# A change to a kernel

A Trainium2 kernel in raw Bass. Each change is traced through the code before it is run; then its result is given, and at the end why.

## The inputs

From the reference program:

~~~python
D_MODEL = 1024
BATCH = 1
SEQ = 512
DEPTH = 1
DEC_BATCH = 8
DEC_SEQ = 4
PAST_LEN = 2048
PAGE_SIZE = 128
DN_HEADS = 8
DN_HEAD_DIM = 128
DN_WIDTH = DN_HEADS * DN_HEAD_DIM
CONV_W = 4
DN_CONV_CH = 3 * DN_WIDTH
DN_CHUNK = 64
NSA_HEADS = 16
NSA_KV_HEADS = 2
NSA_GROUP = NSA_HEADS // NSA_KV_HEADS
NSA_HEAD_DIM = 64
NSA_WIDTH = NSA_HEADS * NSA_HEAD_DIM
NSA_KV_WIDTH = NSA_KV_HEADS * NSA_HEAD_DIM
CMP_BLOCK = 32
CMP_STRIDE = 16
CMP_RATIO = CMP_BLOCK // CMP_STRIDE
SLC_BLOCK = 64
N_SELECT = 16
WINDOW = 512
Q_BLOCK = 64
N_EXPERTS = 64
TOP_K = 6
N_GROUPS = 8
TOPK_GROUPS = 4
D_EXPERT = 256
D_SHARED = 256
ROUTED_SCALE = 2.5
MOE_BLOCK = 128
D_IN_PROJ = 4 * DN_WIDTH + 2 * DN_HEADS + NSA_WIDTH + 6 * NSA_KV_WIDTH + 3 * NSA_HEADS + 2 * D_MODEL
DEEPNORM_ALPHA = (2.0 * DEPTH) ** 0.25
DEEPNORM_BETA = (8.0 * DEPTH) ** -0.25
LN_EPS = 1e-5
RMS_EPS = 1e-6
NEG = -1e30
FORCE_BONUS = 1e6
F32 = jnp.float32
kernel_name = 'hybrid_gdn_nsa_moe_deepnorm_step'
~~~

The reference program's inputs, by name, type and shape:

~~~text
x_prompt: float32 [1, 512, 1024]
x_sample: float32 [8, 4, 1024]
cache_cmp_kv: float32 [1, 160, 128, 2, 2, 64]
cache_slc_kv: float32 [1, 160, 128, 2, 2, 64]
cache_win_kv: float32 [1, 8, 512, 2, 2, 64]
state_delta_S: float32 [1, 8, 8, 128, 128]
state_delta_conv: float32 [1, 8, 3, 3072]
page_table: int32 [8, 16]
w_in: float32 [1, 1024, 8000]
dn_conv_w: float32 [1, 4, 3072]
dn_A_log: float32 [1, 8]
dn_dt_bias: float32 [1, 8]
dn_norm_w: float32 [1, 128]
nsa_cmp_w1: float32 [1, 2, 2048, 64]
nsa_cmp_pos: float32 [1, 2, 32, 64]
nsa_cmp_w2: float32 [1, 2, 64, 64]
w_out: float32 [1, 1024, 1024]
ln1_g: float32 [1, 1024]
ln1_b: float32 [1, 1024]
w_router: float32 [1, 1024, 64]
b_router: float32 [1, 64]
w_exp_gate: float32 [1, 64, 1024, 256]
w_exp_up: float32 [1, 64, 1024, 256]
w_exp_down: float32 [1, 64, 256, 1024]
w_sh_gate: float32 [1, 1024, 256]
w_sh_up: float32 [1, 1024, 256]
w_sh_down: float32 [1, 256, 1024]
ln2_g: float32 [1, 1024]
ln2_b: float32 [1, 1024]
~~~

## The kernel

This version passes the check below. Parts that the changes do not touch are left out, as marked.

~~~python
from contextlib import ExitStack
import numpy as np
import concourse.bass as bass
from concourse import mybir
D = 1024
NP_TOK = 512
NB, NT = 8, 4
NS_TOK = NB * NT
NTOK = NP_TOK + NS_TOK
PAST, PAGE, NPOOL = 2048, 128, 160
NPG = PAST // PAGE
H, DH = 8, 128
CH = 3 * H * DH
QH, KVH, G, HD = 16, 2, 8, 64
# ... lines 15 to 18 left out
P = 128
KD = D // P
NTILE = 5
# ... lines 22 to 27 left out
NCMP_P = 31
NCMP_S = 127
NBLK = 33
TOP_K = 6
ROUTED_SCALE = 2.5
ARENA = 37400
RING = 6
# ... lines 35 to 45 left out
COL_QKV, COL_Z, COL_AB, COL_NQ, COL_KV, COL_NG, COL_MG = 0, 3072, 4096, 4112, 5136, 5904, 5952
KVW = COL_MG - COL_KV
def shape_constants():
# ... lines 49 to 68 left out
    dist = i[:, None] - (m[None, :] - 384)
    c["dist"] = np.where(dist >= 0, dist, 1e32).astype(f)
    tq = np.arange(NP_TOK).reshape(4, P)
    c_end = np.arange(NCMP_S) * 16 + 31
# ... lines 73 to 78 stand in the diff
    rb, rh, rt, rg = row // 64, row // 32 % 2, row // 8 % 4, row % 8
# ... lines 80 to 91 left out
    blk = np.arange(NBLK)
# ... lines 93 to 114 left out
SLOPES = [2.0 ** (-(j + 1) / 2.0) for j in range(QH)]
def build(nc, io):
# ... lines 117 to 119 left out
    AX = mybir.AxisListType
    ctx = ExitStack()
    with ctx:
        def sb(name, shape, dt=fp32):
            return ctx.enter_context(nc.sbuf_tensor(name, shape, dt))
        def sem(name):
            taken.append(nc.alloc_semaphore(name=f"{name}_{stage[0]}"))
            return taken[-1]
# ... lines 128 to 144 left out
        xT = sb("xT", [P, KD, NTOK])
        hT = sb("hT", [P, KD, NTOK])
        kvt = sb("kvt", [P, NTILE, KVW])
        ident = sb("ident", [P, P])
# ... lines 149 to 158 left out
        banks = [ctx.enter_context(nc.psum_tensor(f"bank{i}", [P, 512], fp32)) for i in range(8)]
# ... lines 160 to 172 left out
        b.at = ARENA - RING * D
        wh = [b(KD, P) for _ in range(RING)]
        b.at = 0
# ... lines 176 to 213 left out
        qT = q(8, NTOK)
        mgB = q(8, NTOK)
        otok = q(NTILE, D)
# ... lines 217 to 224 stand in the diff
        keep = q.at
# ... lines 226 to 232 left out
        X = [q(2, 8, 256), otok.rearrange("p t d -> p (t d)")[:, 0:4096].rearrange("p (s j n) -> p s j n", s=2, j=8)]
        Xp = q(2, 8, 64)
        pos_rows = q(P)
# ... lines 236 to 242 stand in the diff
        hp = q(4, 32)
        gk_p = q(2, 32)
        gv_p = q(2, 4, 32)
# ... lines 246 to 265 stand in the diff
        slc_raw = [[v[:, 0:NPG * 256].rearrange("p (t c) -> p t c", c=256) for v in flat],
                   [win_raw[:, 2 * b2:2 * b2 + 2].rearrange("p a t c -> p (a t) c") for b2 in range(2)]]
        KTs = q(2, PAST)
        Ss = q(PAST + NS_TOK)
# ... lines 270 to 275 stand in the diff
        forced = q(NBLK)
# ... lines 277 to 279 left out
        kept = q(4, NBLK)
# ... lines 281 to 287 stand in the diff
        d.at = KD * NTOK
        x1 = d(NTILE, D)
        lnw = d(4, D)
# ... lines 291 to 316 left out
        d.at = keep_d
# ... lines 318 to 328 left out
        d.at = AHEAD
# ... lines 330 to 336 left out
        d.at = keep_d
# ... lines 338 to 351 left out
        cmp_rows = nc.dram_tensor("cmp_rows", (NP_TOK, 256), fp32).ap()
# ... lines 353 to 387 left out
        wh_in = [sem(f"wh_in{i}") for i in range(RING)]
# ... lines 389 to 445 left out
        def _(sp):
            for t, (name, dst) in enumerate((("ident", ident[:, :]), ("tri", tri[:, :]), ("tri_s", tri_s[:, :]),
                                             ("same_s", same_s[:, :]), ("causal_t", causal_t[:, :]),
                                             ("causal_ts", causal_ts[:, :]), ("rows_s", rows_s[:, :]))):
                sp.dma_start(dst, io[name]).then_inc(consts_in, 16)
# ... lines 451 to 458 left out
            for n in range(3):
                cols = slice(n * 256, n * 256 + 256)
                dst = io[("out2", "out3", "out4")[n]][0, 0].rearrange("(t p) s h d -> p t (s h d)", p=P)
                sp.dma_start(dst, kvt[:, 0:4, cols]).then_inc(kv_out, 16)
                rows = kvt[0:NS_TOK, 4, cols]
                if n < 2:
                    dst = io[("out7", "out8")[n]][0].rearrange("b t s h d -> (b t) (s h d)")
# ... lines 466 to 998 left out
        wh_in = [sem(f"wh_in{i}") for i in range(RING)]
        ids_in = sem("ids_in")
        w1_in = sem("w1_in")
        c2_in = sem("c2_in")
# ... lines 1003 to 1007 left out
        q_zeroed = sem("q_zeroed")
# ... lines 1009 to 1013 left out
        pg_banked = sem("pg_banked")
# ... lines 1015 to 1021 left out
        cmpk_saved = sem("cmpk_saved")
# ... lines 1023 to 1050 stand in the diff
        win_in = [sem(f"win_in{n}") for n in range(4)]
# ... lines 1052 to 1071 left out
        of_ready = sem("of_ready")
        page_in = [sem(f"page_in{i}") for i in range(QUADS)]
        def quads_from(i, s, u, kv):
            rows = banks[2 * (i % 2) + s][kv * HD:kv * HD + HD, :]
            return rows.rearrange("p (c u a n) -> p u c a n", c=2, u=2, a=4)[:, u]
        def quads_of(i, s, u, kv):
            b, t = divmod(i - 1, 4)
            dst = Xp[u * HD:u * HD + HD, s] if i == 0 else X[b % 2][u * HD:u * HD + HD, s]
            dst = dst.rearrange("p (a c) (h n) -> p h c a n", c=2, h=2)[:, kv]
# ... lines 1081 to 1084 left out
        def _(sp):
            w = io["w_in"][0].rearrange("(k p) n -> p k n", p=P)
            sp.dma_start(page_all[:, :], io["page_table"].rearrange("(o b) p -> o (b p)", o=1).to_broadcast([P, NB * NPG])).then_inc(ids_in, 16)
            sp.dma_start(page_ids[0:1, :], io["page_table"].rearrange("(o b) p -> o (b p)", o=1)).then_inc(ids_in, 16)
            sp.dma_start(quad_cmp, io["quad_cmp"]).then_inc(ids_in, 16)
            for n in range(16):
                if n == RING:
                    w1 = io["nsa_cmp_w1"][0].rearrange("s (r j u d) e -> s r (u d) j e", r=2, j=8, u=2)
                    for s in range(2):
                        for r in range(2):
                            sp.dma_start(Wx[:, s, :, r * HD:(r + 1) * HD], w1[s, r]).then_inc(w1_in, 16)
                    rows = cmp_rows.rearrange("(n a r) c -> a n (r c)", a=4, r=4)
                    for a in range(4):
# ... lines 1098 to 1123 stand in the diff
                sp.dma_start(dst, io[name]).then_inc(dec_in, 16)
            sp.dma_start(new_bias_s, io["new_bias_s"].rearrange("p (a k) -> p a k", a=4)).then_inc(dec_in, 16)
            win_pool = io["cache_win_kv"][0].rearrange("b (t p) s h d -> b p t (s h d)", p=P)
# ... lines 1127 to 1133 stand in the diff
                sp.dma_start(o_scratch[br + 1, 2 * pair:2 * pair + 2].rearrange("b h t (g d) -> (b h t g) d", g=G), orow).then_inc(od_out, 16)
                if (pair, br) == (3, 1):
                    selected_pages(1, 0)
# ... lines 1137 to 1150 left out
        def _(pe):
# ... lines 1152 to 1158 stand in the diff
                    for k in range(KD):
                        last = mm(banks[2 * (n % 2) + half][:, 0:HALF], wh[blk % RING][:, k, :],
# ... lines 1161 to 1167 stand in the diff
                    pe.wait_ge(pg_saved_a, i - 1)
# ... lines 1169 to 1172 left out
                last.then_inc(pg_banked, 1)
# ... lines 1174 to 1180 left out
            def second_layer(b):
                pe.wait_ge(gelu_done, b + 2)
                pe.wait_ge(cmpk_saved, b + 1)
                pe.wait_ge(cmpv_saved, b + 1)
# ... lines 1185 to 1201 left out
            for s in range(2):
                for j0 in (0, 4):
                    last = first_layer(banks[4][:, s * 64:s * 64 + 64], Xp, s, j0)
            last.then_inc(hid_banked, 1)
# ... lines 1206 to 1213 stand in the diff
            for b in range(NB):
# ... lines 1215 to 1218 left out
                for s in range(2):
                    for j0 in (0, 4):
                        if b + 1 < NB:
                            turn_page(4 * (b + 1) + 2 * s + j0 // 4)
                        last = first_layer(banks[4 + b % 2][:, s * 256:s * 256 + 256], X[b % 2], s, j0)
                last.then_inc(hid_banked, 1)
# ... lines 1225 to 1298 stand in the diff
            last.then_inc(qd_banked, 1)
# ... lines 1300 to 1304 left out
            for job, (pair, br) in enumerate(SAMPLE_JOBS):
                if br < 0:
# ... lines 1307 to 1313 left out
                    tr(banks[1][0:NCMP_S, 0:P], Ss[:, 0:NCMP_S], ident[:, :]).then_inc(ptd_banked, 1)
# ... lines 1315 to 1330 left out
                rows = slc_raw[pair % 2] if br == 0 else [win_raw[:, pair, 0:4], win_raw[:, pair, 4:8]]
# ... lines 1332 to 1362 left out
                for b2 in range(2):
                    half = slice(64 * b2, 64 * b2 + 64)
                    for j in range(ntile):
                        mm(banks[6][half, 0:P], PTs[:, j, half], rows[b2][:, j, P:256], start=(j == 0), stop=False)
                    last = mm(banks[6][half, 0:P], PTs[0:NS_TOK, 16, half], kvt[0:NS_TOK, 4, (br + 1) * 256 + P:(br + 2) * 256],
# ... lines 1368 to 1379 stand in the diff
                    last.then_inc(of_banked, 1)
        @block.scalar
        def _(sc):
            actv = nc.scalar.activation
            step = Steps(sc, act_step)
            for n in range(16):
                sc.wait_ge(prj_banked, n + 1)
                dst = qT[:, n] if n < 8 else mgB[:, n - 8]
# ... lines 1388 to 1393 left out
            actv(gt[0:NS_TOK, 4], kvt[0:NS_TOK, 4, 768:816], ACT.Tanh, scale=0.5).then_inc(gt_tanh, 1)
            def save_quads(i):
                sc.wait_ge(pg_banked, i + 1)
                for u in range(2):
# ... lines 1398 to 1403 stand in the diff
            save_quads(1)
            sc.wait_ge(posr_banked, 2)
            actv(cbias[0:HD], banks[5][0:HD, 0:2], ACT.Copy).then_inc(posr_saved, 1)
            sc.wait_ge(hid_banked, 1)
# ... lines 1408 to 1414 stand in the diff
            last.then_inc(gelu_done, 1)
# ... lines 1416 to 1422 stand in the diff
                        save_quads(4 * (b + 1) + 1 + n)
                sc.wait_ge(hid_banked, b + 2)
                actv(hsh[0:HD, :, 0:NCMP_S], banks[4 + b % 2][HD:P, :].rearrange("p (m n) -> p m n", m=4)[:, :, 1:P], ACT.Copy).then_inc(half_saved, 1)
                sc.wait_ge(hsum_ready, b + 2)
                if b >= 1:
                    sc.wait_ge(cmpo_banked, b + 1)
                    actv(kcT_s[:, b - 1], banks[6][:, 0:NCMP_S], ACT.Copy).then_inc(cmpk_saved, 1)
# ... lines 1430 to 1469 stand in the diff
            ktg = 0
            ptd = 0
            for job, (pair, br) in enumerate(SAMPLE_JOBS):
                nk = (NCMP_S, PAST + NS_TOK, WIN + NS_TOK)[br + 1]
                if br >= 0:
                    ntile = (16, 4)[br]
                    for g in range(2 * ntile // 4):
                        sc.wait_ge(ks_banked, ktg + 1)
                        b2, c0 = divmod(4 * g, ntile)
                        actv(KTs[:, b2, c0 * P:c0 * P + 512], banks[4 + ktg % 2][:, :], ACT.Copy).then_inc(ks_saved, 1)
                        ktg += 1
                sc.wait_ge(sd_max, job + 1)
                actv(Ss[:, 0:nk], Ss[:, 0:nk], ACT.Exp, bias=sst[:, 1:2], accum_out=sst[:, 2:3]).then_inc(sd_sum, 1)
# ... lines 1483 to 1497 left out
        def _(pool):
# ... lines 1499 to 1504 stand in the diff
                    pool.wait_ge(pg_banked, n - QUADS + 2)
                    pool.sem_inc(quad_turns, 1)
                if n == QUADS:
                    step(nc.gpsimd.memset(gv_p[0:HD], 0.0), q_zeroed)
                nc.gpsimd.indirect_dma_start(out=pages[n % QUADS], out_offset=None, in_=cmp_quads,
                                             in_offset=bass.IndirectOffsetOnAxis(ap=quad_i[:, n:n + 1], axis=0),
# ... lines 1511 to 1527 stand in the diff
            V = nc.vector
            dve.wait_ge(ids_in, 48)
# ... lines 1530 to 1538 left out
            def save_quads(i):
                dve.wait_ge(pg_banked, i + 1)
# ... lines 1541 to 1548 left out
            for s in range(2):
                last = V.scalar_tensor_tensor(hp[0:HD, 2 * s:2 * s + 2, 0:NCMP_P],
                                              banks[4][0:HD, s * 64:s * 64 + 64].rearrange("p (m n) -> p m n", m=2)[:, :, 0:NCMP_P],
                                              cbias[0:HD, s:s + 1], hp[0:HD, 2 * s:2 * s + 2, 0:NCMP_P], ALU.add, ALU.add)
            last.then_inc(hsum_ready, 1)
            save_quads(2)
# ... lines 1555 to 1561 stand in the diff
                        save_quads(4 * (b + 1) + 1 + n)
# ... lines 1563 to 1570 left out
                if b >= 1:
                    dve.wait_ge(cmpo_banked, b + 1)
# ... lines 1573 to 1638 stand in the diff
                nk = (NCMP_S, PAST + NS_TOK, WIN + NS_TOK)[br + 1]
# ... lines 1640 to 1642 left out
                else:
                    bias = (slc_bias_s, win_bias_s)[br]
# ... lines 1645 to 1680 left out
# ... lines 1681 to 1690 stand in the diff
                                         mgB[:, ks, t0:t0 + n], ALU.mult))
                    step(V.tensor_tensor(hT[:, ks, t0:t0 + n], hT[:, ks, t0:t0 + n], mgB[:, ks, t0:t0 + n], ALU.add), of_ready)
# ... lines 1693 to 1726 left out
        def _(sp):
            sp.dma_start(x1[:, 0:4, :], io["x_prompt"][0].rearrange("(t p) d -> p t d", p=P)).then_inc(d_in, 16)
            sp.dma_start(x1[0:NS_TOK, 4, :], io["x_sample"].rearrange("b t d -> (b t) d")).then_inc(d_in, 16)
            for n, name in enumerate(("ln1_g", "ln1_b", "ln2_g", "ln2_b")):
                sp.dma_start(lnw[:, n], io[name].to_broadcast([P, D])).then_inc(d_in, 16)
            sp.dma_start(wr, io["w_router"][0].rearrange("(k p) n -> p k n", p=P)).then_inc(r_in, 16)
            sp.dma_start(brow, io["b_router"].to_broadcast([P, NE])).then_inc(r_in, 16)
            sp.dma_start(before8, io["before8"].rearrange("p (a b) -> p a b", a=G)).then_inc(r_in, 16)
# ... lines 1735 to 1749 left out
        def _(pe):
            mm, tr = nc.tensor.matmul, nc.tensor.transpose
# ... lines 1752 to 1812 left out
        def _(sc):
            actv = nc.scalar.activation
            step = Steps(sc, act_step)
            for t in range(NTILE):
# ... lines 1817 to 1819 left out
                actv(lnst[0:n, 3:4], lnst[0:n, 2:3], ACT.Exp, scale=-0.5).then_inc(rstd_ready, 1)
# ... lines 1821 to 1828 left out
            actv(rt[0], rt[0], ACT.Exp, scale=-1.0).then_inc(sc_exp, 1)
# ... lines 1830 to 1837 left out
        def _(dve):
# ... lines 1839 to 1883 left out
            wide = gs.rearrange("p t (o i) -> p t o i", o=1).to_broadcast([P, NTILE, G, G])
# ... lines 1885 to 2169 left out
        def for_each_expert(eng, expert, before=None):
# ... lines 2171 to 2336 left out
def kernel(**inputs):
# ... lines 2338 to 2343 left out
    for name, v in named.items():
        arrays[f"in_{name}"] = v
        io[name] = nc.dram_tensor(f"in_{name}", v.shape, mybir.dt.from_np(v.dtype), kind="ExternalInput").ap()
    for i, shape in enumerate(OUTS):
        io[f"out{i}"] = nc.dram_tensor(f"out_{i}", shape, mybir.dt.float32, kind="ExternalOutput").ap()
# ... lines 2349 to 2351 left out
~~~

## The check

Each version is built for the chip and then run in the instruction-level simulator with its race detector on. The run must end, and the outputs must be finite and agree with the reference within bounds. A version can fail by a data race, a semaphore race, a deadlock, NaN or inf, wrong values, a read of memory that it has not written, or a refusal by the build. The simulator fills memory that was never written with NaN and refuses most reads of bytes that still belong to an earlier tile. The race detector takes semaphore waits and drains, with what follows from them, as order. Queue order serves between TensorE's matmuls and transposes, except in the row-tile case below; on another engine it does not order a compute instruction's write after an earlier compute instruction's read, whatever the distance. It also counts as data races, when nothing orders them, two engines on one PSUM bank and 32-partition quadrant, reads included; two matmuls from different row tiles of one tiling mode into one bank and quadrant; and two Pool instructions in which different Q7 cores both read or both write the same 16 partitions, the cores being counted from each operand's start partition. A wait on an engine's compute instruction covers its earlier compute instructions. Most reads of SBUF or PSUM bytes last written under another tensor's name are refused, padding included.

## Change 1, to the kernel above

~~~diff
--- before.py
+++ after.py
@@ -73,6 +73,7 @@
     ok = c_end[None, None, :NCMP_P] <= tq[:, :, None]
     bias = -slope[None, None, :, None] * (tq[:, :, None, None] - c_end[None, None, None, :NCMP_P]).astype(f)
     bias = np.where(ok[:, :, None, :], bias, NEG)
+    bias = bias.reshape(4, P, KVH, G, NCMP_P).transpose(0, 1, 3, 2, 4).reshape(4, P, QH, NCMP_P)
     c["cmp_bias"] = bias.transpose(1, 0, 2, 3).reshape(P, 4 * QH * NCMP_P).astype(f)
     c["cmp_any"] = ok.any(-1).T.astype(f)
     row = np.arange(P)
@@ -217,8 +218,10 @@
         gt = q(NTILE, QH * 3)
         kcT_s = q(NB, NCMP_S)
         vc_s = q(NB, P)
-        kcT_p = q(2, 32)
-        vc_p = q(P)
+        kcT_p = q(32)
+        vc_p = q(4, HD)
+        kt_at = q.at
+        KT = q(2, NP_TOK)
         knT = q(2, NS_TOK)
         QD = q(NB, 64)
         small = q(64)
@@ -236,7 +239,6 @@
         posT = q(2, 16)
         W2k = q(HD)
         W2v = q(HD)
-        W2kd = q(2, HD)
         hsh = q(4, P)
         hsum = q(4, P)
         gkv = q(4, P)
@@ -246,20 +248,36 @@
         cbias = q(2)
         assert q.at <= ARENA
         q.at = keep
-        dupK = q(4, 4, P)
-        KT = q(4, NP_TOK)
+        hbias = [q(2, NP_TOK) for _ in range(3)]
         dist = q(NP_TOK)
-        hbias = q(2, NP_TOK)
-        sc_p = [q(2, NP_TOK), q(2, NP_TOK)]
-        PT = [q(2, 4, P), q(2, 4, P)]
         cmp_bias = q(4, QH, NCMP_P)
         cmp_any = q(4)
+        sc_p = [q(2, 2, NP_TOK) for _ in range(4)]
         sc_c = q(QH, 32)
-        PcT = q(4, P)
-        qd_rows = q(D)
-        cst = [q(QH), q(QH)]
-        ast = [q(8) for _ in range(4)]
+        PcT = [q(4, P) for _ in range(2)]
+        cst = q(QH)
+        ast = [q(16) for _ in range(4)]
         assert q.at <= ARENA
+        PT = [v[:, 0:4096].rearrange("p (r k j n) -> p r k j n", r=2, k=4, j=2)
+              for v in (otok.rearrange("p t d -> p (t d)"), xT.rearrange("p k n -> p (k n)"))]
+        STEPS = [(t, j) for t in range(4) for j in range(G)]
+        NSTEP, NUNIT = len(STEPS), len(STEPS) // 2
+        def cmp_at(t):
+            return 8 * t - 5 if t else -3
+        FILLS, CMP_FILL, PCT_FILL, P_FILL = [], {}, {}, {}
+        for i in range(-3, NSTEP):
+            for t in range(4):
+                if cmp_at(t) == i:
+                    CMP_FILL[t] = len(FILLS)
+                    FILLS += ["v", "v"]
+                if cmp_at(t) + 3 == i:
+                    PCT_FILL[t] = len(FILLS)
+                    FILLS += ["a"]
+            if i >= 0:
+                P_FILL[i] = len(FILLS)
+                FILLS += ["a"] * (STEPS[i][0] + 1)
+        def unit_gates(t, j):
+            return gt[:, t].rearrange("p (g j b) -> p g j b", g=KVH, b=3)[:, :, j, 1:3]
         q.at = keep
         win_raw = q(4, 8, 256)
         flat = [v.rearrange("p k n -> p (k n)") for v in (xT, qT)]
@@ -270,6 +288,8 @@
         PTs = q(17, P)
         slc_bias_s = q(PAST)
         win_bias_s = q(WIN)
+        assert q.at <= ARENA, q.at
+        q.at = kt_at
         new_bias_s = q(4, NS_TOK)
         cmp_bias_s = q(NCMP_S)
         cover = q(NBLK)
@@ -281,7 +301,7 @@
         sst = q(32)
         orow = q(HD)
         imp = q(NBLK)
-        assert q.at <= ARENA, q.at
+        assert q.at <= kt_at + 2 * NP_TOK, q.at
         odec = slc_raw[1][0][:, 0:12, :].rearrange("p a b -> p (a b)")
         SAMPLE_JOBS = [(pair, br) for pair in range(4) for br in (-1, 1)] + [(pair, 0) for pair in range(4)]
         d = Carve()
@@ -1023,28 +1043,24 @@
         cmpv_saved = sem("cmpv_saved")
         gt_tanh = sem("gt_tanh")
         gt_ready = sem("gt_ready")
-        dup_ready = sem("dup_ready")
+        fac_ready = sem("fac_ready")
+        norm_v = sem("norm_v")
+        norm_p = sem("norm_p")
+        tp_banked = sem("tp_banked")
+        tp_saved_a = sem("tp_saved_a")
+        tp_saved_v = sem("tp_saved_v")
+        pv_banked = sem("pv_banked")
+        mg_ready = sem("mg_ready")
         kt_banked = sem("kt_banked")
         kt_saved = sem("kt_saved")
-        cs_banked = sem("cs_banked")
         cs_max = sem("cs_max")
         cs_exp = sem("cs_exp")
         cs_ready = sem("cs_ready")
-        pct_banked = sem("pct_banked")
-        pct_saved = sem("pct_saved")
-        co_banked = sem("co_banked")
-        co_saved = sem("co_saved")
         hb_ready = sem("hb_ready")
         at_banked = sem("at_banked")
         at_max = sem("at_max")
         at_exp = sem("at_exp")
-        at_tr_banked = sem("at_tr_banked")
-        at_pt_saved = sem("at_pt_saved")
-        at_pt_saved_v = sem("at_pt_saved_v")
-        at_o_banked = sem("at_o_banked")
         at_done = sem("at_done")
-        qr_banked = sem("qr_banked")
-        qr_saved = sem("qr_saved")
         qd_banked = sem("qd_banked")
         qd_ready = sem("qd_ready")
         slc_in = [sem("slc_in0"), sem("slc_in1")]
@@ -1098,26 +1114,30 @@
                         sp.dma_start(page_p[32 * a:32 * a + 32], rows[a]).then_inc(rows_p_in, 16)
                 if n >= RING:
                     sp.wait_ge(prj_banked, n - RING + 1)
-                c0 = COL_NQ + n * P if n < 8 else COL_MG + D + (n - 8) * P
-                sp.dma_start(wh[n % RING], w[:, :, c0:c0 + P]).then_inc(wh_in[n % RING], 16)
+                if n < G:
+                    src = w[:, :, COL_NQ:COL_NQ + D].rearrange("p k (g j d) -> j p k g d", g=KVH, j=G)[n]
+                    for g in range(KVH):
+                        sp.dma_start(wh[n % RING][:, :, g * HD:g * HD + HD], src[:, :, g]).then_inc(wh_in[n % RING], 16)
+                else:
+                    c0 = COL_MG + D + (n - 8) * P
+                    sp.dma_start(wh[n % RING], w[:, :, c0:c0 + P]).then_inc(wh_in[n % RING], 16)
             sp.wait_ge(prj_banked, 16)
             sp.dma_start(pos_rows[0:32], io["nsa_cmp_pos"][0].rearrange("s (m u) d -> (s m) (u d)", u=2)).then_inc(c2_in, 16)
             w2 = io["nsa_cmp_w2"][0]
-            for dst, n in ((W2k[0:HD], 0), (W2v[0:HD], 1), (W2kd[0:HD, 0], 0), (W2kd[0:HD, 1], 0)):
+            for dst, n in ((W2k[0:HD], 0), (W2v[0:HD], 1)):
                 sp.dma_start(dst, w2[n]).then_inc(c2_in, 16)
             slc_pool = io["cache_slc_kv"][0].rearrange("n p s h d -> n p (s h d)")
             def selected_pages(pair, b2):
                 with sp.Fori(0, NPG) as i:
                     page = sp.value_load(page_ids[0:1, bass.ds(i + NPG * (2 * pair + b2), 1)], min_val=0, max_val=NPOOL - 1)
                     sp.dma_start(slc_raw[pair % 2][b2][:, bass.ds(i, 1), :], slc_pool[bass.ds(page, 1)].rearrange("o p c -> p o c")).then_inc(slc_in[pair % 2], 16)
-            sp.wait_ge(ids_in, 48)
-            selected_pages(0, 0)
-            sp.wait_ge(cmpk_saved, 1 + NB)
-            sp.wait_ge(cmpv_saved, 1 + NB)
+            sp.wait_ge(pg_banked, 4 * NB + 1)
             sp.dma_start(dist, io["dist"]).then_inc(att_in, 16)
             sp.dma_start(cmp_bias, io["cmp_bias"].rearrange("p (t h c) -> p t h c", t=4, h=QH)).then_inc(att_in, 16)
             sp.dma_start(cmp_any, io["cmp_any"]).then_inc(att_in, 16)
-            sp.wait_ge(at_done, 64)
+            sp.wait_ge(ids_in, 48)
+            sp.wait_ge(at_done, NUNIT)
+            selected_pages(0, 0)
             sp.wait_ge(qd_ready, 1)
             for dst, name in ((slc_bias_s, "slc_bias_s"), (win_bias_s, "win_bias_s"), (cmp_bias_s, "cmp_bias_s"),
                               (cover[0:NCMP_S], "cover"), (forced, "forced"), (group, "group"), (kv_rows, "kv_rows")):
@@ -1127,7 +1147,6 @@
             for pair in range(4):
                 for b2 in range(2):
                     sp.dma_start(win_raw[:, pair, 4 * b2:4 * b2 + 4, :], win_pool[2 * pair + b2]).then_inc(win_in[pair], 16)
-            sp.wait_ge(qr_banked, 1)
             selected_pages(0, 1)
             for job, (pair, br) in enumerate(SAMPLE_JOBS):
                 sp.wait_ge(od_saved, job + 1)
@@ -1152,7 +1171,7 @@
             mm, tr = nc.tensor.matmul, nc.tensor.transpose
             for n in range(16):
                 blk = n
-                pe.wait_ge(wh_in[blk % RING], 16 * (blk // RING + 1))
+                pe.wait_ge(wh_in[blk % RING], 16 * sum(KVH if b < G else 1 for b in range(blk % RING, blk + 1, RING)))
                 if n >= 2:
                     pe.wait_ge(prj_saved, n - 1)
                 for half in range(2):
@@ -1161,7 +1180,11 @@
                                   xT[:, k, half * HALF:(half + 1) * HALF], start=(k == 0), stop=(k == KD - 1))
                 last.then_inc(prj_banked, 1)
             pe.wait_ge(prj_saved, 16)
-            pe.wait_ge(c2_in, 16 * 5)
+            for br in range(2):
+                for t in range(4):
+                    last = tr(banks[6 + br][:, t * P:t * P + P], kvt[:, t, (br + 1) * 256:(br + 1) * 256 + P], ident[:, :])
+                last.then_inc(kt_banked, 1)
+            pe.wait_ge(c2_in, 16 * 3)
             tr(banks[4][:, 0:32], pos_rows[0:32, :], ident[0:32, 0:32]).then_inc(posr_banked, 1)
             def turn_quads(i, src):
                 if i >= 2:
@@ -1206,8 +1229,9 @@
             for n in range(1, 4):
                 turn_page(n)
             pe.wait_ge(gelu_done, 1)
+            pe.wait_ge(kt_saved, 2)
             for kv in range(2):
-                mm(banks[6][:, kv * 32:kv * 32 + NCMP_P], W2kd[0:HD], gk_p[0:HD, kv, 0:NCMP_P], start=True, stop=True)
+                mm(banks[6][kv * HD:kv * HD + HD, 0:NCMP_P], W2k[0:HD], gk_p[0:HD, kv, 0:NCMP_P], start=True, stop=True)
             for kv in range(2):
                 last = mm(banks[7][:, kv * HD:kv * HD + HD], gv_p[0:HD, kv], W2v[0:HD], start=True, stop=True)
             last.then_inc(cmpo_banked, 1)
@@ -1225,74 +1249,78 @@
                 if b >= 1:
                     second_layer(b - 1)
             second_layer(NB - 1)
-            pe.wait_ge(dup_ready, 1)
-            for n in range(4):
-                if n >= 2:
-                    pe.wait_ge(kt_saved, n - 1)
+            def await_fill(f):
+                if f >= 0:
+                    pe.wait_ge(tp_saved_a if FILLS[f] == "a" else tp_saved_v, FILLS[0:f + 1].count(FILLS[f]))
+            def scores(i):
+                t, j = STEPS[i]
+                for br in range(2):
+                    if i >= 1:
+                        pe.wait_ge(at_max, 4 * (i - 1) + 2 * br + 2)
+                    for g in range(KVH):
+                        half = slice(g * HD, g * HD + HD)
+                        last = mm(banks[2 * br + g][:, 0:(t + 1) * P], qT[half, j, t * P:t * P + P], KT[half, br, 0:(t + 1) * P], start=True, stop=True)
+                    last.then_inc(at_banked, 1)
+            def cmp_scores(t):
+                f = CMP_FILL[t]
+                await_fill(f - 2)
+                await_fill(f - 1)
+                for j in range(G):
+                    for g in range(KVH):
+                        half = slice(g * HD, g * HD + HD)
+                        last = mm(banks[4 + (f + g) % 2][:, j * 32:j * 32 + NCMP_P], qT[half, j, t * P:t * P + P], kcT_p[half, 0:NCMP_P],
+                                  start=True, stop=True)
+                last.then_inc(tp_banked, 2)
+            def turn_cmp(t):
+                f = PCT_FILL[t]
+                await_fill(f - 2)
+                pe.wait_ge(cs_ready, t + 1)
+                for m in range(4):
+                    last = tr(banks[4 + f % 2][:, m * P:m * P + P], sc_c[:, 4 * m:4 * m + 4, :].rearrange("p a b -> p (a b)"), ident[:, :])
+                last.then_inc(tp_banked, 1)
+            def turn_weights(i):
+                t, j = STEPS[i]
+                pe.wait_ge(norm_v, i + 1)
+                pe.wait_ge(norm_p, i + 1)
+                for k in range(t + 1):
+                    f = P_FILL[i] + k
+                    await_fill(f - 2)
+                    for br in range(2):
+                        for g in range(KVH):
+                            last = tr(banks[4 + f % 2][:, (2 * br + g) * P:(2 * br + g + 1) * P], sc_p[i % 4][:, g, br, k * P:k * P + P], ident[:, :])
+                    last.then_inc(tp_banked, 1)
+            def values(u):
+                t, j0 = STEPS[2 * u]
+                m = j0 // 2
+                if u >= 2:
+                    pe.wait_ge(mg_ready, u - 1)
+                last_fill = P_FILL[2 * u + 1] + t
+                pe.wait_ge(tp_saved_a, FILLS[0:last_fill + 1].count("a"))
+                out = banks[6 + u % 2]
+                for i in range(4):
+                    par, g = divmod(i, 2)
+                    mm(out[par * HD:par * HD + HD, g * P:g * P + P], vc_p[:, i], PcT[t % 2][:, m], start=(g == 0), stop=False)
+                for br in range(2):
+                    for k in range(t + 1):
+                        for g in range(KVH):
+                            c0 = (br + 1) * 256 + P + g * HD
+                            for par in range(2):
+                                last = mm(out[par * HD:par * HD + HD, g * P:g * P + P], kvt[:, k, c0:c0 + HD],
+                                          PT[u % 2][:, br, k, par, g * P:g * P + P], start=False, stop=(br == 1 and k == t and g == 1))
+                last.then_inc(pv_banked, 1)
+            for i in range(-3, NSTEP + 1):
+                if i + 3 < NSTEP:
+                    scores(i + 3)
                 for t in range(4):
-                    last = tr(banks[n % 2][:, t * P:t * P + P], dupK[:, n, t], ident[:, :])
-                last.then_inc(kt_banked, 1)
-            pe.wait_ge(kt_saved, 4)
-            for t in range(4):
-                if t >= 1:
-                    pe.wait_ge(co_saved, t)
-                for hd in range(QH):
-                    half = slice(hd % 2 * 64, hd % 2 * 64 + 64)
-                    last = mm(banks[4 * (hd % 2)][:, hd // 2 * 32:hd // 2 * 32 + NCMP_P], qT[half, hd // 2, t * P:t * P + P],
-                              kcT_p[half, hd // 8, 0:NCMP_P], start=True, stop=True)
-                last.then_inc(cs_banked, 1)
-                pe.wait_ge(cs_ready, t + 1)
-                for j in range(4):
-                    last = tr(banks[1][:, j * P:j * P + P], sc_c[:, 4 * j:4 * j + 4, :].rearrange("p a b -> p (a b)"), ident[:, :])
-                last.then_inc(pct_banked, 1)
-                pe.wait_ge(pct_saved, t + 1)
-                for hd in range(QH):
-                    rows = slice(hd % 4 * 32, hd % 4 * 32 + 32)
-                    kv = hd // 8
-                    last = mm(banks[(2, 3, 5, 6)[hd % 4]][:, hd // 4 * 64:hd // 4 * 64 + 64], PcT[rows, hd // 4], vc_p[rows, kv * 64:kv * 64 + 64],
-                              start=True, stop=True)
-                last.then_inc(co_banked, 1)
-            pe.wait_ge(co_saved, 4)
-            def scores(i):
-                hd, t = divmod(i, 4)
-                if i >= 2:
-                    pe.wait_ge(at_max, 2 * (i - 1))
-                half = slice(hd % 2 * 64, hd % 2 * 64 + 64)
-                for br in range(2):
-                    last = mm(banks[2 * (i % 2) + br][:, 0:(t + 1) * P], qT[half, hd // 2, t * P:t * P + P],
-                              KT[half, 2 * br + hd // 8, 0:(t + 1) * P], start=True, stop=True)
-                last.then_inc(at_banked, 1)
-            def values(i):
-                hd, t = divmod(i, 4)
-                pe.wait_ge(at_pt_saved, i + 1)
-                pe.wait_ge(at_pt_saved_v, i + 1)
-                if i >= 2:
-                    pe.wait_ge(at_done, i - 1)
-                for br in range(2):
-                    c0 = (br + 1) * 256 + P + hd // 8 * 64
-                    for k in range(t + 1):
-                        last = mm(banks[6 + i % 2][:, br * 64:br * 64 + 64], PT[i % 2][:, br, k], kvt[:, k, c0:c0 + 64],
-                                  start=(k == 0), stop=(k == t))
-                last.then_inc(at_o_banked, 1)
-            scores(0)
-            for i in range(64):
-                if i + 1 < 64:
-                    scores(i + 1)
-                if i >= 1:
-                    values(i - 1)
-                pe.wait_ge(at_exp, i + 1)
-                for br in range(2):
-                    for k in range(i % 4 + 1):
-                        last = tr(banks[4 + br][:, k * P:k * P + P], sc_p[i % 2][:, br, k * P:k * P + P], ident[:, :])
-                last.then_inc(at_tr_banked, 1)
-            values(63)
-            pe.wait_ge(at_done, 64)
-            for m in range(8):
-                last = tr(banks[m // 4][0:NS_TOK, m % 4 * P:m % 4 * P + P], qT[:, m, NP_TOK:], ident[:, :])
-            last.then_inc(qr_banked, 1)
-            pe.wait_ge(qr_saved, 1)
-            for g in range(G):
-                last = tr(banks[2][:, g * NS_TOK:(g + 1) * NS_TOK], dupK[0:NS_TOK, g // 4, g % 4], ident[0:NS_TOK, 0:NS_TOK])
+                    if cmp_at(t) == i:
+                        cmp_scores(t)
+                    if cmp_at(t) + 3 == i:
+                        turn_cmp(t)
+                if 0 <= i < NSTEP:
+                    turn_weights(i)
+                if i >= 2 and i % 2 == 0:
+                    values(i // 2 - 1)
+            pe.wait_ge(at_done, NUNIT)
             for br in range(2):
                 last = tr(banks[3][:, br * NS_TOK:(br + 1) * NS_TOK], kvt[0:NS_TOK, 4, (br + 1) * 256:(br + 1) * 256 + P],
                           ident[0:NS_TOK, 0:NS_TOK])
@@ -1368,12 +1396,10 @@
                               start=False, stop=True)
                 last.then_inc(od_banked, 1)
             pe.wait_ge(odec_ready, 1)
-            for t in range(NTILE):
+            for t in range(4, NTILE):
                 _, n = tok(t)
                 for half in range(2):
-                    i = 2 * t + half
-                    if i >= 2:
-                        pe.wait_ge(of_ready, i - 1)
+                    i = half
                     for k in range(4):
                         last = tr(banks[i % 2][:, k * P:k * P + n], otok[0:n, t, (4 * half + k) * P:(4 * half + k + 1) * P],
                                   ident[0:n, 0:n])
@@ -1398,6 +1424,9 @@
                     for kv in range(2):
                         last = actv(quads_of(i, 0, u, kv), quads_from(i, 0, u, kv), ACT.Copy)
                 last.then_inc(pg_saved_a, 1)
+            for br in range(2):
+                sc.wait_ge(kt_banked, br + 1)
+                actv(KT[:, br], banks[6 + br][:, :], ACT.Copy).then_inc(kt_saved, 1)
             sc.wait_ge(posr_banked, 1)
             actv(posT, banks[4][:, 0:32].rearrange("p (s n) -> p s n", s=2), ACT.Copy).then_inc(posr_saved, 1)
             save_quads(0)
@@ -1408,7 +1437,7 @@
             actv(hp[0:HD, :, 0:NCMP_P], banks[4][HD:P, 0:128].rearrange("p (m n) -> p m n", m=4)[:, :, 1:32], ACT.Copy).then_inc(half_saved, 1)
             save_quads(2)
             sc.wait_ge(hsum_ready, 1)
-            sc.wait_ge(q_zeroed, 2)
+            sc.wait_ge(q_zeroed, 3)
             actv(gk_p[0:HD, :, 0:NCMP_P], hp[0:HD, 0:2, 0:NCMP_P], ACT.Gelu_apprx_tanh)
             for m in range(4):
                 last = actv(gv_p[0:HD, :, m, 0:NCMP_P], hp[0:HD, 2:4, 0:NCMP_P], ACT.Gelu_apprx_tanh)
@@ -1416,7 +1445,7 @@
             save_quads(3)
             save_quads(4)
             sc.wait_ge(cmpo_banked, 1)
-            actv(kcT_p[:, :, 0:NCMP_P], banks[6][:, 0:64].rearrange("p (k n) -> p k n", k=2)[:, :, 0:NCMP_P], ACT.Copy).then_inc(cmpk_saved, 1)
+            actv(kcT_p[:, 0:NCMP_P], banks[6][:, 0:NCMP_P], ACT.Copy).then_inc(cmpk_saved, 1)
             for b in range(NB):
                 if b + 1 < NB:
                     for n in range(4):
@@ -1430,40 +1459,35 @@
                 actv(gkv[0:HD, :, 0:NCMP_S], hsum[0:HD, :, 0:NCMP_S], ACT.Gelu_apprx_tanh).then_inc(gelu_done, 1)
             sc.wait_ge(cmpo_banked, NB + 1)
             actv(kcT_s[:, NB - 1], banks[6][:, 0:NCMP_S], ACT.Copy).then_inc(cmpk_saved, 1)
-            for n in range(4):
-                sc.wait_ge(kt_banked, n + 1)
-                actv(KT[:, n], banks[n % 2][:, :], ACT.Copy).then_inc(kt_saved, 1)
-            for t in range(4):
-                sc.wait_ge(cs_max, t + 1)
-                actv(sc_c[:, :, 0:NCMP_P], sc_c[:, :, 0:NCMP_P], ACT.Exp).then_inc(cs_exp, 1)
-                sc.wait_ge(pct_banked, t + 1)
-                actv(PcT, banks[1][:, :].rearrange("p (j n) -> p j n", j=4), ACT.Copy).then_inc(pct_saved, 1)
-                sc.wait_ge(co_banked, t + 1)
-                for j in range(4):
-                    last = actv(otok[:, t].rearrange("p (a j d) -> p j a d", j=4, d=HD)[:, j],
-                                banks[(2, 3, 5, 6)[j]][:, 0:256].rearrange("p (a d) -> p a d", d=HD), ACT.Copy)
-                last.then_inc(co_saved, 1)
             def exps(i):
-                n = (i % 4 + 1) * P
-                sc.wait_ge(at_max, 2 * (i + 1))
+                n = (STEPS[i][0] + 1) * P
+                a = ast[i % 4]
                 for br in range(2):
-                    last = actv(sc_p[i % 2][:, br, 0:n], sc_p[i % 2][:, br, 0:n], ACT.Exp, scale=-1.0, bias=ast[i % 4][:, br:br + 1],
-                                accum_out=ast[i % 4][:, 4 + br:5 + br])
+                    for g in range(KVH):
+                        e = 2 * g + br
+                        sc.wait_ge(at_max, 4 * i + 2 * br + g + 1)
+                        last = actv(sc_p[i % 4][:, g, br, 0:n], sc_p[i % 4][:, g, br, 0:n], ACT.Exp, scale=-1.0, bias=a[:, e:e + 1],
+                                    accum_out=a[:, 4 + e:5 + e])
                 last.then_inc(at_exp, 1)
-            exps(0)
-            for i in range(64):
-                sc.wait_ge(at_tr_banked, i + 1)
-                if i >= 2:
-                    sc.wait_ge(at_o_banked, i - 1)
-                n = i % 4 + 1
-                actv(PT[i % 2][:, 0, 0:n], banks[4][:, 0:n * P].rearrange("p (k n) -> p k n", n=P), ACT.Copy).then_inc(at_pt_saved, 1)
-                if i + 1 < 64:
-                    exps(i + 1)
-            sc.wait_ge(qr_banked, 1)
-            for half in range(2):
-                src = banks[half][0:NS_TOK, :].rearrange("p (g d) -> p g d", g=G)
-                last = actv(dupK[0:NS_TOK, 0:2].rearrange("p a b c -> p (a b) c")[:, :, half * 64:half * 64 + 64], src, ACT.Copy)
-            last.then_inc(qr_saved, 1)
+            for i in range(-2, NSTEP):
+                if i + 2 < NSTEP:
+                    exps(i + 2)
+                for t in range(4):
+                    if cmp_at(t) + 1 == i:
+                        sc.wait_ge(cs_max, t + 1)
+                        actv(sc_c[:, :, 0:NCMP_P], sc_c[:, :, 0:NCMP_P], ACT.Exp).then_inc(cs_exp, 1)
+                    if cmp_at(t) + 3 == i:
+                        f = PCT_FILL[t]
+                        sc.wait_ge(tp_banked, f + 1)
+                        actv(PcT[t % 2], banks[4 + f % 2][:, :].rearrange("p (j n) -> p j n", j=4), ACT.Copy).then_inc(tp_saved_a, 1)
+                if i >= 0:
+                    for k in range(STEPS[i][0] + 1):
+                        f = P_FILL[i] + k
+                        u = i // 2
+                        sc.wait_ge(tp_banked, f + 1)
+                        if u >= 2:
+                            sc.wait_ge(pv_banked, u - 1)
+                        actv(PT[u % 2][:, :, k, i % 2], banks[4 + f % 2][:, :].rearrange("p (r n) -> p r n", r=2), ACT.Copy).then_inc(tp_saved_a, 1)
             sc.wait_ge(qd_banked, 1)
             actv(knT, banks[3][:, 0:2 * NS_TOK].rearrange("p (b n) -> p b n", b=2), ACT.Copy).then_inc(kn_saved, 1)
             sc.wait_ge(dec_in, 16 * 8)
@@ -1499,6 +1523,7 @@
             step = Steps(pool, pool_step)
             cmp_quads = io["cache_cmp_kv"][0].rearrange("n (q r) s h d -> (n q) (r s h d)", r=4)
             step(nc.gpsimd.memset(QD, 0.0), q_zeroed)
+            step(nc.gpsimd.memset(vc_p, 0.0), q_zeroed)
             pool.wait_ge(quad_ready, 1)
             for n in range(4 * NB):
                 if n >= QUADS:
@@ -1511,17 +1536,36 @@
                                              bounds_check=NPOOL * 32 - 1, oob_is_err=False).then_inc(page_in[n % QUADS], 16)
             pool.wait_ge(cmpk_saved, 1 + NB)
             pool.wait_ge(cmpv_saved, 1 + NB)
-            for br in range(2):
-                for kv in range(2):
-                    c0 = (br + 1) * 256 + kv * 64
-                    for half in range(2):
-                        step(nc.gpsimd.tensor_copy(dupK[:, 2 * br + kv, :, half * 64:half * 64 + 64], kvt[:, 0:4, c0:c0 + 64]))
-            step(nc.gpsimd.memset(sc_c, 0.0), dup_ready)
+            step(nc.gpsimd.memset(sc_c, 0.0), q_zeroed)
             pool.wait_ge(att_in, 16 * 3)
-            for hd in range(QH):
-                if hd >= 2:
-                    pool.wait_ge(at_max, 8 * (hd - 1))
-                step(nc.gpsimd.tensor_scalar(hbias[:, hd % 2], dist, -8.0 * SLOPES[hd], None, ALU.mult), hb_ready)
+            def slopes(i):
+                t, j = STEPS[i]
+                n = (t + 1) * P
+                if i >= 3:
+                    pool.wait_ge(at_max, 4 * (i - 2))
+                for g in range(KVH):
+                    last = nc.gpsimd.tensor_scalar(hbias[i % 3][:, g, 0:n], dist[:, NP_TOK - n:], -8.0 * SLOPES[g * G + j], None, ALU.mult)
+                last.then_inc(hb_ready, 1)
+            def gated(i):
+                n = (STEPS[i][0] + 1) * P
+                pool.wait_ge(at_exp, i + 1)
+                pool.wait_ge(fac_ready, i + 1)
+                nc.gpsimd.tensor_scalar(sc_p[i % 4][:, 1, 1, 0:n], sc_p[i % 4][:, 1, 1, 0:n], ast[i % 4][:, 15:16], None, ALU.mult).then_inc(norm_p, 1)
+            def merged(u):
+                t, j0 = STEPS[2 * u]
+                m = j0 // 2
+                h = hT.rearrange("p (g m) n -> p g m n", g=KVH)[:, :, m, t * P:t * P + P]
+                pool.wait_ge(mg_ready, u + 1)
+                nc.gpsimd.tensor_tensor(h, h, mgB.rearrange("p (g m) n -> p g m n", g=KVH)[:, :, m, t * P:t * P + P], ALU.add).then_inc(at_done, 1)
+            for i in range(3):
+                slopes(i)
+            for i in range(-1, NSTEP + 3):
+                if i + 4 < NSTEP:
+                    slopes(i + 4)
+                if i + 1 < NSTEP:
+                    gated(i + 1)
+                if i >= 4 and i % 2 == 0:
+                    merged(i // 2 - 2)
         @block.vector
         def _(dve):
             step = Steps(dve, dve_step)
@@ -1555,7 +1599,10 @@
             save_quads(3)
             save_quads(4)
             dve.wait_ge(cmpo_banked, 1)
-            V.tensor_copy(vc_p, banks[7][:, 0:P]).then_inc(cmpv_saved, 1)
+            dve.wait_ge(q_zeroed, 2)
+            for i in range(4):
+                last = V.tensor_copy(vc_p[32 * i:32 * i + 32, i], banks[7][32 * i:32 * i + 32, i % 2 * HD:i % 2 * HD + HD])
+            last.then_inc(cmpv_saved, 1)
             for b in range(NB):
                 if b + 1 < NB:
                     for n in range(4):
@@ -1573,66 +1620,75 @@
                     V.tensor_copy(vc_s[0:NCMP_S, b - 1], banks[7][0:NCMP_S, 0:P]).then_inc(cmpv_saved, 1)
             dve.wait_ge(cmpo_banked, NB + 1)
             V.tensor_copy(vc_s[0:NCMP_S, NB - 1], banks[7][0:NCMP_S, 0:P]).then_inc(cmpv_saved, 1)
-            dve.wait_ge(dup_ready, 1)
+            dve.wait_ge(q_zeroed, 4)
             dve.wait_ge(att_in, 16 * 3)
             g4 = gt.rearrange("p t (h b) -> p t h b", b=3)
-            for t in range(4):
-                live = sc_c[:, :, 0:NCMP_P]
-                wide = lambda v: v.rearrange("p (h o) -> p h o", o=1).to_broadcast([P, QH, NCMP_P])
-                dve.wait_ge(cs_banked, t + 1)
+            live = sc_c[:, :, 0:NCMP_P]
+            wide = cst.rearrange("p (h o) -> p h o", o=1).to_broadcast([P, QH, NCMP_P])
+            def cmp_maxima(t):
+                f = CMP_FILL[t]
+                dve.wait_ge(tp_banked, f + 2)
                 if t >= 1:
-                    dve.wait_ge(pct_banked, t)
-                for odd in range(2):
-                    step(V.scalar_tensor_tensor(live.rearrange("p (h o) c -> p o h c", o=2)[:, odd],
-                                                banks[4 * odd][:, 0:256].rearrange("p (h c) -> p h c", c=32)[:, :, 0:NCMP_P], 0.125,
-                                                cmp_bias[:, t].rearrange("p (h o) c -> p o h c", o=2)[:, odd], ALU.mult, ALU.add))
-                step(V.tensor_reduce(cst[0], live, AX.X, ALU.max))
-                step(V.tensor_tensor(live, live, wide(cst[0]), ALU.subtract), cs_max)
+                    dve.wait_ge(tp_banked, PCT_FILL[t - 1] + 1)
+                for g in range(KVH):
+                    last = V.scalar_tensor_tensor(live.rearrange("p (j g) c -> p g j c", g=KVH)[:, g],
+                                                  banks[4 + (f + g) % 2][:, 0:256].rearrange("p (j c) -> p j c", c=32)[:, :, 0:NCMP_P], 0.125,
+                                                  cmp_bias[:, t].rearrange("p (j g) c -> p g j c", g=KVH)[:, g], ALU.mult, ALU.add)
+                    step(last, tp_saved_v)
+                step(V.tensor_reduce(cst, live, AX.X, ALU.max))
+                step(V.tensor_tensor(live, live, wide, ALU.subtract), cs_max)
+            def cmp_weights(t):
                 dve.wait_ge(cs_exp, t + 1)
-                step(V.tensor_reduce(cst[0], live, AX.X, ALU.add))
-                step(V.reciprocal(cst[0], cst[0]))
-                step(V.tensor_scalar(cst[0], cst[0], cmp_any[:, t:t + 1], None, ALU.mult))
-                step(V.tensor_tensor(cst[0], cst[0], g4[:, t, :, 0], ALU.mult))
-                step(V.tensor_tensor(live, live, wide(cst[0]), ALU.mult), cs_ready)
-            dve.wait_ge(co_saved, 4)
+                step(V.tensor_reduce(cst, live, AX.X, ALU.add))
+                step(V.reciprocal(cst, cst))
+                step(V.scalar_tensor_tensor(cst.rearrange("p (j g) -> p j g", g=KVH), cst.rearrange("p (j g) -> p j g", g=KVH), cmp_any[:, t:t + 1],
+                                            gt[:, t].rearrange("p (g j b) -> p j g b", g=KVH, b=3)[:, :, :, 0], ALU.mult, ALU.mult))
+                step(V.tensor_tensor(live, live, wide, ALU.mult), cs_ready)
             def maxima(i):
-                hd, t = divmod(i, 4)
+                t, j = STEPS[i]
                 n = (t + 1) * P
-                dve.wait_ge(at_banked, i + 1)
-                dve.wait_ge(hb_ready, hd + 1)
-                if i >= 2:
-                    dve.wait_ge(at_tr_banked, i - 1)
+                dve.wait_ge(hb_ready, i + 1)
+                if i >= 4:
+                    dve.wait_ge(tp_banked, P_FILL[i - 4] + STEPS[i - 4][0] + 1)
                 for br in range(2):
-                    V.tensor_tensor_reduce(out=sc_p[i % 2][:, br, 0:n], in0=banks[2 * (i % 2) + br][:, 0:n],
-                                           in1=hbias[:, hd % 2, NP_TOK - n:], scale=-0.125, scalar=3e38, op0=ALU.add, op1=ALU.min,
-                                           accum_out=ast[i % 4][:, br:br + 1]).then_inc(at_max, 1)
-            def combine(i):
-                hd, t = divmod(i, 4)
+                    dve.wait_ge(at_banked, 2 * i + br + 1)
+                    for g in range(KVH):
+                        e = 2 * g + br
+                        V.tensor_tensor_reduce(out=sc_p[i % 4][:, g, br, 0:n], in0=banks[2 * br + g][:, 0:n],
+                                               in1=hbias[i % 3][:, g, 0:n], scale=-0.125, scalar=3e38, op0=ALU.add, op1=ALU.min,
+                                               accum_out=ast[i % 4][:, e:e + 1]).then_inc(at_max, 1)
+            def weights(i):
+                t, j = STEPS[i]
+                n = (t + 1) * P
                 a = ast[i % 4]
-                dst = otok[:, t, hd * 64:hd * 64 + 64]
-                dve.wait_ge(at_o_banked, i + 1)
-                step(V.reciprocal(a[:, 6:8], a[:, 4:6]))
-                step(V.tensor_tensor(a[:, 6:8], a[:, 6:8], g4[:, t, hd, 1:3], ALU.mult))
-                step(V.scalar_tensor_tensor(dst, banks[6 + i % 2][:, 0:64], a[:, 6:7], dst, ALU.mult, ALU.add))
-                step(V.scalar_tensor_tensor(dst, banks[6 + i % 2][:, 64:128], a[:, 7:8], dst, ALU.mult, ALU.add), at_done)
-            maxima(0)
-            for i in range(64):
-                if i + 1 < 64:
-                    maxima(i + 1)
-                dve.wait_ge(at_tr_banked, i + 1)
-                if i >= 2:
-                    dve.wait_ge(at_o_banked, i - 1)
-                n = i % 4 + 1
-                V.tensor_copy(PT[i % 2][:, 1, 0:n], banks[5][:, 0:n * P].rearrange("p (k n) -> p k n", n=P)).then_inc(at_pt_saved_v, 1)
-                if i >= 1:
-                    combine(i - 1)
-            combine(63)
-            dve.wait_ge(qd_banked, 1)
-            dve.wait_ge(q_zeroed, 2)
+                dve.wait_ge(at_exp, i + 1)
+                step(V.reciprocal(a[:, 8:12], a[:, 4:8]))
+                step(V.tensor_tensor(a[:, 12:16].rearrange("p (g b) -> p g b", g=KVH), a[:, 8:12].rearrange("p (g b) -> p g b", g=KVH),
+                                     unit_gates(t, j), ALU.mult), fac_ready)
+                for e in range(3):
+                    last = V.tensor_scalar(sc_p[i % 4][:, e // 2, e % 2, 0:n], sc_p[i % 4][:, e // 2, e % 2, 0:n], a[:, 12 + e:13 + e], None, ALU.mult)
+                last.then_inc(norm_v, 1)
+            def merge(u):
+                t, j0 = STEPS[2 * u]
+                gate = mgB.rearrange("p (g m) n -> p g m n", g=KVH)[:, :, j0 // 2, t * P:t * P + P]
+                dve.wait_ge(pv_banked, u + 1)
+                V.tensor_tensor(gate, banks[6 + u % 2][:, 0:2 * P].rearrange("p (g n) -> p g n", g=KVH), gate, ALU.mult).then_inc(mg_ready, 1)
+            for i in range(-3, NSTEP + 2):
+                if i + 3 < NSTEP:
+                    maxima(i + 3)
+                for t in range(4):
+                    if cmp_at(t) == i:
+                        cmp_maxima(t)
+                    if cmp_at(t) + 2 == i:
+                        cmp_weights(t)
+                if 0 <= i + 1 < NSTEP:
+                    weights(i + 1)
+                if i >= 3 and i % 2 == 1:
+                    merge(i // 2 - 1)
             for kv in range(2):
                 half = slice(kv * 64, kv * 64 + 64)
                 last = V.tensor_copy(QD[half, :, kv * 32:kv * 32 + 32].rearrange("p b (t g) -> p b t g", g=G),
-                                     banks[2][half, 0:256].rearrange("p (g b t) -> p b t g", g=G, t=NT))
+                                     qT[half, :, NP_TOK:].rearrange("p g (b t) -> p b t g", t=NT))
             step(last, qd_ready)
             dve.wait_ge(dec_in, 16 * 8)
             for job, (pair, br) in enumerate(SAMPLE_JOBS):
@@ -1681,10 +1737,10 @@
             step(V.tensor_tensor(od[2], od[2], og[2], ALU.mult))
             step(V.tensor_tensor(o4, o4, od[1], ALU.add))
             step(V.tensor_tensor(o4, o4, od[2], ALU.add), odec_ready)
-            for t in range(NTILE):
+            for t in range(4, NTILE):
                 t0, n = tok(t)
                 for half in range(2):
-                    i = 2 * t + half
+                    i = half
                     ks = slice(4 * half, 4 * half + 4)
                     dve.wait_ge(of_banked, i + 1)
                     step(V.tensor_tensor(mgB[:, ks, t0:t0 + n], banks[i % 2][:, :].rearrange("p (k n) -> p k n", k=4)[:, :, 0:n],
~~~

### Trace

1. The diff in order:
   - `cmp_bias` is reordered to (j g) heads. `kcT_p` shrinks to 32, `vc_p` grows to (4,64), and `KT` becomes (2,512) at `kt_at`. `W2kd` goes.
   - The attention carve gets 3 `hbias`, 4 `sc_p` and 2 `PcT`. `PT` is laid over `otok` and `xT`. Fill tables `FILLS`, `CMP_FILL`, `PCT_FILL` and `P_FILL` are new.
   - Small decode buffers overlay `KT`. Semaphores are swapped.
   - SP loads q weights as two DMAs per block, reads `att_in` data after `pg_banked`, and moves `selected_pages(0, 0)` later.
   - PE, ACT, Pool and DVE get a new pipeline of 32 steps and 16 units. The final transposes keep only t=4.

2. Space. The visible carve up to `small`, taken from 0, is 4352+4352+5120+240+1016+1024+32+256 = 16392 words (`kt_at`), then 1024+64+512+64 = 18056 (`keep`). Attention adds 3072+512+1984+4+8192+512+1024+16+64 = 15380, giving 33436 of 37400. Decode adds 8192+4096+2080+2176+2048+512 = 19104, giving 37160 words = 148640 bytes of 149600. That is 960 bytes spare. It rests on `q` starting at 0, which is in left-out lines. The visible small decode buffers total about 582 of the 1024 words over `KT`; three lines are left out. The sums do not show an overflow.

3. Weight DMAs. Does the shared semaphore count? Block 0 waits 16*2, block 6 waits 16*4, block 12 waits 16*(2+2+1)=80. SP issued 32, 64 and 80 on those rings, so each wait needs every increment issued so far; the next block comes only after `prj_banked`. Q columns land at partition g*64+d, slot j, as `scores`, `kcT_p[half]` and the new `QD` copy expect.

4. `q_zeroed`: `QD` 1, `vc_p` 2, `gv_p` 3, `sc_c` 4. ACT waits 3 before `gv_p`, DVE waits 2 before `vc_p`, then 4 before `sc_c`. All come from Pool in order. `c2_in` has three DMAs and PE waits 16*3. Uses of `W2kd` in left-out lines cannot be seen.

5. Banks 6 and 7 first hold the `KT` transposes. PE has `pe.wait_ge(kt_saved, 2)` before the prompt second layer. The two `kcT_p` matmuls use rows 0:64 both times and write partitions 0:64 and 64:128: one row tile, two column tiles, no conflict.

6. Early loads. `dist` and `cmp_bias` sit at keep+3072 to keep+5568 and now wait only `pg_banked` 33 (turns 0 to 32). Could `Wx`, 2048 words and still read by `first_layer`, lie there? Its carve is among left-out lines, so the printed lines do not decide it. If those words are page buffers, PE has read them all by count 33. `hbias` occupies the first 3072 words and Pool writes it only after `cmpk_saved` and `cmpv_saved` reach 9.

7. Fills. i=-3: "v","v" (0,1). i=0: PcT fill 2, P fill 3. Step 1 is 4, step 2 is 5; i=3: "v","v" 6,7, P fill 8. PE issues in that order; `cmp_scores` adds 2 to `tp_banked` and `cmp_maxima` waits f+2. Fill 8 awaits fill 6, bank 4, which `step(last, tp_saved_v)` frees before DVE reads bank 5. The g=0 and g=1 matmuls, different row tiles, go to different banks; in `scores` they take `banks[2*br+g]`, so no two row tiles share a bank.

8. `scores` reuse: step i, br waits 4(i-1)+2br+2, the second g read of that branch. DVE waits `at_banked` 2i+br+1. `hbias[i%3]`: wait 4(i-2) means step i-3 is fully read. `sc_p[i%4]` waits the last transpose of i-4. That transpose followed `norm_v` and `norm_p`, hence also ACT's exps and Pool's scaling. The `ast` columns close by the same chain, including DVE's rewrite of 12:16, because `at_exp` follows a later DVE `at_max`.

9. Deadlock at the start? PE scores(0), cmp(0), scores(1..3); DVE maxima(0..2), then `cmp_weights(0)` after ACT's exp at i=-2, then weights(0) after `exps(0)`. PE's turn at i=0 has `cs_ready` 1, `norm_v` 1 and `norm_p` 1 (Pool waited `at_max` 4, then `at_exp` 1 and `fac_ready` 1). Middle, u=6: ACT at step 12 waits `pv_banked` 5, made by values(4) at PE i=10; values(6) at i=14 waits `mg_ready` 5, merge(4) at DVE i=11. Last: values(15) at i=32, merge(15) at i=33, merged(15) at i=34, all inside their ranges. No cycle.

10. `values`. par=0,g=0 starts and clears the bank's bits on partitions 0:64; g=1 with start=False then overwrites its clear columns. par=1 does so on 64:128. The Trainium skill's PSUM page states bits are cleared per bank and written quadrants, so the sum survives. Block i of `PcT` is head j=2m+i//2, g=i%2; `vc_p[32i:32i+32, i]` holds kv i%2, zeros elsewhere. Bank rows repeat the 32 blocks four times through `gv_p`. The output is feature-major in chunk 4g+m, which matches `mgB` and `hT` "(g m)".

11. `PT` sources are (2br+g)*128 columns, split r=2, n=256, and read at `g * P`: consistent. `PT[0]` covers `otok` words 0:4096, leaving tile 4 for decode; `X[1]` there was last read before `scores`. `PcT[0]` is rewritten after the i=14 turn, past values(3) at i=8. `unit_gates` order e=2g+br matches columns 12+e.

12. Handing over to decode. `selected_pages(0, 0)` into `xT` waits `at_done` 16: Pool after DVE after the last PE read. `selected_pages(0, 1)` into `qT` lost `qr_banked`, but SP already waited `qd_ready`, raised by the last `qT` reader. `KT` overlay DMAs follow both. PE writes bank 3 after `at_done`. The removed `dve.wait_ge(qd_banked, 1)` guarded bank 2, no longer read. `of_banked` counts 1 and 2 match i=half.

13. Engine rules: Pool's new instructions touch only SBUF, including the pointer scalar `ast[:,15:16]`; each DVE instruction has at most one PSUM input. The riskiest new access is the early `cmp_bias` DMA over conversion buffers, closed on the printed lines by `sp.wait_ge(pg_banked, 4 * NB + 1)` if that range is page space. The other exposed point is the narrow decode space. No fault follows from the printed lines; the forecast is a pass.

Verdict before the run: it passes the check (chance of passing: 80 in 100).

### Result

The version passed the check. It also gave the right result on a Trainium2 chip.

## Why change 1 passed

A near version deadlocked:

~~~text
DeadlockException: Deadlock detected!
simulate(): machine quiescent with 43 timeline(s) still parked — deadlock:
  core 0 I-5179: parked on SemWait { wait: SyncWait { sync_type: semaphore, id: 161, ant_name: Some("at_done_1"), wait_mode: sem_ge_imm, wait_value: Some(16), wait_reg: None }, receive_overhead_ns: 0 }
  core 0 I-6566: parked on SemWait { wait: SyncWait { sync_type: semaphore, id: 149, ant_name: Some("tp_saved_v_1"), wait_mode: sem_ge_imm, wait_value: Some(3), wait_reg: None }, receive_overhead_ns: 29 }
[cut]
~~~

From that version to this one:

~~~diff
--- before.py
+++ after.py
@@ -1678,5 +1678,5 @@
                     maxima(i + 3)
                 for t in range(4):
-                    if cmp_at(t) + 1 == i:
+                    if cmp_at(t) == i:
                         cmp_maxima(t)
                     if cmp_at(t) + 2 == i:
~~~

The weakest place is the order of DVE work around a compressed-score fill. At i=3 PE issues `scores(6)`, then `cmp_scores(1)` as fills 6 and 7 (both "v"), then `turn_weights(3)` as fill 8. Banks alternate by fill, so fill 8 first waits for fill 6, the third "v": `tp_saved_v` 3.

Here `if cmp_at(t) == i:` makes DVE run `maxima(6)` and then `cmp_maxima(1)` in its own trip i=3. `maxima(6)` needs `tp_banked` 6 from step 2, scores already issued, and `hb_ready` 7, for which Pool's `slopes(6)` waits only on `at_max` 16, from DVE's earlier `maxima(3)`. `cmp_maxima(1)` needs `tp_banked` 8, which fills 6 and 7 give. It raises `tp_saved_v` to 3 and 4, and PE goes on.

The near version ran it at `cmp_at(t) + 1 == i`, so `maxima(7)` came first on DVE. That call waits for `tp_banked` 9 (fill 8) and for `at_banked` from `scores(7)`, both behind PE's wait. The message shows `tp_saved_v_1` with wait value 3, likely PE in `turn_weights(3)`. The wait on `at_done_1` for 16 is likely SP, parked as a consequence. The rule comes from the code: each engine meets its waits in program order, so the wait must be fed by work not queued behind its own result. The near version on a chip: not run.

The trace in hindsight. The forecast was right. Step 7 came nearest the real risk: it found that fill 8 awaits fill 6 and that `cmp_maxima` frees it. Step 9 declared "No cycle" from the start, u=6 and the last unit, without checking DVE's order of `maxima(6)`, `cmp_maxima(1)` and `maxima(7)` at i=3 and 4, where the near version hung. Step 13 named the `cmp_bias` load as riskiest instead. Steps 2 and 6 leaned on left-out lines: the origin of `q`, three left-out lines among the small decode buffers and the place of `Wx`. The pass settles for the checker that the space fits and that the early load raises no reported race. The correct chip result was reported separately.

To carry over. When a software pipeline over several engines shares alternating PSUM banks through one fill counter, trace the first steady trip where another kind of fill joins in, and check that the consumer frees it before its next wait on a later fill.
